# A change to a kernel

A Trainium2 kernel in raw Bass. Each change is traced through the code before it is run; then its result is given, and at the end why.

## The inputs

From the reference program:

~~~python
D_MODEL = 1024
BATCH = 1
SEQ = 256
DEPTH = 2
N_MIXERS = 2
N_MAMBA = (DEPTH + 1) // 2
N_MOBA = DEPTH // 2
SSM_EXPAND = 2
SSM_D_INNER = SSM_EXPAND * D_MODEL
SSM_HEAD_DIM = 64
SSM_HEADS = SSM_D_INNER // SSM_HEAD_DIM
SSM_GROUPS = 8
SSM_HEADS_PER_GROUP = SSM_HEADS // SSM_GROUPS
SSM_STATE = 128
SSM_CONV = 4
SSM_CHUNK = 256
SSM_CONV_DIM = SSM_D_INNER + 2 * SSM_GROUPS * SSM_STATE
SSM_IN_DIM = SSM_D_INNER + SSM_CONV_DIM + SSM_HEADS
ATTN_HEAD_DIM = 64
ATTN_HEADS = D_MODEL // ATTN_HEAD_DIM
MOBA_BLOCK = 256
MOBA_TOPK = 3
MOBA_Q_CHUNK = 16
ALIBI_MAX_BIAS = 8.0
D_FF = 2816
RMS_EPS = 1e-6
N_CONV_LAYERS = (DEPTH + N_MIXERS - 1) // N_MIXERS
N_NSA_LAYERS = DEPTH // N_MIXERS
CONV_WIDTH = 31
N_HEADS = 16
HEAD_DIM = 64
N_KV = 4
GROUP = N_HEADS // N_KV
ROT_DIM = HEAD_DIM // 4
ROPE_THETA = 500000.0
CMP_LEN = 32
CMP_STRIDE = 16
CMP_HIDDEN = 256
SEL_LEN = 64
SEL_TOPK = 16
WINDOW = 512
Q_BLOCK = 128
FFN_CONV_WIDTH = 3
EPS = 1e-6
PROJ_COLS = sum(PROJ_SIZES)
def setup_inputs(seed=0):
    out = dict(first_inputs(seed))
    for name, value in second_inputs(seed + 1).items():
        if name != "x":
            out[name + "_2"] = value
    return out
def setup_inputs(seed=0):
    import zlib
    import numpy as np
    out = dict(_drawn_inputs(seed))
    spreads = {}
    factors = {'ssm_conv_b': 6.036,
     'ssm_d': 4.882,
     'ssm_norm_w': 2.967,
     'conv_b_pw1_2': 3.838,
     'conv_ln_b_2': 4.021,
     'nsa_q_norm_2': 8.0,
     'nsa_kc_norm_2': 8.0,
     'nsa_ks_norm_2': 8.0,
     'nsa_kw_norm_2': 8.0,
     'nsa_pe_k_2': 8.0,
     'ffn_b_dw_2': 4.318}
    for name, (base, spread) in spreads.items():
        noise = np.random.default_rng([zlib.crc32(name.encode()), seed]).standard_normal(out[name].shape)
        drawn = base * np.exp(spread * noise) if base else spread * noise
        out[name] = __import__('jax').numpy.asarray(drawn.astype(out[name].dtype))
    for name, factor in factors.items():
        out[name] = (out[name] * factor).astype(out[name].dtype)
    return out
~~~

## The kernel

This version passes the check below. Parts that the changes do not touch are left out, as marked.

~~~python
from contextlib import ExitStack
import numpy as np
import concourse.bass as bass
from concourse import mybir
F32 = mybir.dt.float32
BF16 = mybir.dt.bfloat16
F32R = mybir.dt.float32r
ALU = mybir.AluOpType
ACT = mybir.ActivationFunctionType
AX_X = mybir.AxisListType.X
P = 128
L = 256
# ... lines 13 to 23 left out
HD = 64
# ... lines 25 to 36 left out
MOD_ORDER = list(range(8)) + list(range(12, 24)) + list(range(8, 12)) + list(range(24, 72))
# ... lines 38 to 40 left out
LAYERS = [("ffn0", FSLOTS), ("ssm", 24 + 8), ("ffn1", FSLOTS), ("ffn2", FSLOTS), ("moba", 12 + 4),
          ("ffn3", FSLOTS), ("conf", 8 + 4), ("cffn0", FSLOTS), ("nsa", 10 + 4 + 4), ("cffn1", FSLOTS)]
# ... lines 43 to 57 left out
SMALL = {"w_dt": 0, "w_gl": KD * SH, "ck2": KD * SH + KD * 48, "cv2": KD * SH + KD * 48 + 2 * HD}
# ... lines 59 to 99 left out
    def link(self, ins, behind=0):
# ... lines 101 to 103 left out
def build(nc, x_in, c_in, vec_in, small_in, con_in, mod_in, w_in, out):
    with ExitStack() as ctx:
# ... lines 106 to 202 left out
        HEAD_START = 2
        WOVEN = ((0, 1), (2,), (3,), (4,))
        Pb_nsa = [pairs_of(0, 2)[:, b] for b in range(2)] + Pb_h
# ... lines 206 to 217 left out
        vcmp = part(9872, 4, HD)
# ... lines 219 to 228 left out
        PC = part(5120, 4, L)
# ... lines 230 to 243 left out
        hidr = spare(5120, 2, 512)
# ... lines 245 to 287 left out
        gu = ctx.enter_context(nc.psum_tensor("gu", [P, 4, 512], F32))
        up, stat, misc = gu[:, 0:2, :], gu[:, 2, :], gu[:, 3, :]
# ... lines 290 to 322 left out
        stat_ready = sem("stat_ready")
        rcp_ready = sem("rcp_ready")
        spread_ready = sem("spread_ready")
        root_ready = sem("root_ready")
# ... lines 327 to 371 left out
        head_inv = sem("head_inv")
        head_spread = sem("head_spread")
        head_used = sem("head_used")
# ... lines 375 to 387 left out
        vcmp_done = sem("vcmp_done")
        vcmp_ready = sem("vcmp_ready")
# ... lines 390 to 393 left out
        cmp_turned = sem("cmp_turned")
        cmp_ready = sem("cmp_ready")
# ... lines 396 to 425 left out
        BARE_NORMS = ("ssm", "moba", "nsa")
# ... lines 427 to 429 left out
        TURN = {"ffn0": 0, "ssm": 0, "ffn1": 2, "ffn2": 2, "moba": 2, "ffn3": 0, "conf": 0, "cffn0": 0, "nsa": 0, "cffn1": 2}
# ... lines 431 to 441 left out
        def buffer_of(n0, s):
            if n0 == AT_SLOT["ssm"] and s < 24:
                return s % 2
            if n0 == AT_SLOT["nsa"]:
                s = SPLIT_NSA.index(s)
            return (s + TURN_AT[n0]) % 3
        def pairs_moba():
            for j in range(KD):
                yield dict(q=Q, k=K, v=V, kt=j, tile=j, vcol=[(2 * j + e) * HD for e in (0, 1)],
                           slope=[2.0 ** (-8.0 * (2 * j + e + 1) / AH) for e in (0, 1)], gate=None, first=True, last=True,
                           cmp=None)
        def pairs_nsa():
            for j in range(KD):
                h = j // 4 * 8 + j % 4
                g = h // 4
                for b, (k, vc) in enumerate(((KS, 0), (KW, 256))):
                    yield dict(q=QR, k=k, v=V_nsa, kt=g // 2, tile=j, vcol=[vc + (g + e) * HD for e in (0, 1)], slope=None,
                               gate=h * NB + 1 + b, first=b == 0, last=b == 1, cmp=(h % 4, g))
        @block.sync
        def _(sp):
# ... lines 462 to 509 left out
            n0, f0 = AT_SLOT["nsa"], FREE_AT["cffn1"] - 10
# ... lines 511 to 526 left out
        def _(pool):
# ... lines 528 to 531 left out
            def attention(units, base, Pb, out=None):
                def low(j):
                    pool.wait_ge(ohi_ready, base["o"] + j + 1)
                    pool.tensor_tensor(O_lo[:, j, :], O[:, j, :], O_hi[:, j, :].bitcast(F32), ALU.subtract).then_inc(h_ready, 1)
                units = list(units)
                per = len(units) // KD
                for u in range(len(units) + 1):
                    if u < len(units):
                        b = u % PBUF
                        pool.wait_ge(norm_ready, base["u"] + u + 1)
                        for tt, (c0, c1) in enumerate(((0, P), (P, TRI))):
                            ins = pool.tensor_tensor(Pb[b][:, :, c0:c1], Pb[b][:, :, c0:c1],
                                                     psum_[:, b, tt, :].unsqueeze(2).to_broadcast([P, 2, c1 - c0]),
                                                     ALU.mult)
                        ins.then_inc(p_ready, 1)
                    t = u - LAG - 3
                    if t >= 0 and (t + 1) % per == 0:
                        low(t // per)
                for j in range((len(units) - LAG - 2) // per, KD):
                    low(j)
# ... lines 552 to 612 left out
            def nsa(n0):
# ... lines 614 to 619 left out
                def blocks(c, src, swapped, pe_name, z):
                    pool.wait_ge(swap_landed[c], 32)
                    z5 = z[:, :, 0:60].rearrange("p l (a b n) -> p l a b n", a=2, b=2)
                    for par in range(2):
                        rows = slice(par * HD, (par + 1) * HD)
                        for g in range(4):
                            tok = (src if g % 2 == par else swapped)[rows, g // 2, :]
                            tok = bass.AP(tok.tensor, tok.offset + par, [list(tok.ap[0]), [2, 16], [16, NCMP]])
# ... lines 628 to 654 left out
                pool.memset(hidr, 0.0)
# ... lines 656 to 672 left out
            attention(pairs_moba(), UNITS["moba"], Pb_moba)
# ... lines 674 to 687 left out
            bare_add(9 * KD, nsa_square, ADDED * BARE_NORMS.index("nsa"))
            nsa(AT_SLOT["nsa"])
            attention(pairs_nsa(), UNITS["nsa"], Pb_nsa)
            ffn("cffn1")
        @block.tensor
        def _(pe):
            state = dict(h=0, free=0, sq=0, misc=0, split=-PLAIN_SLOTS, hid=0, rcp=0, conv=0)
# ... lines 695 to 698 left out
            def spread_root():
                state["rcp"] += 1
                pe.wait_ge(rcp_ready, state["rcp"])
                for tt in range(2):
                    ins = mm(stat[:, L + tt * P:L + (tt + 1) * P], rtok[:, tt:tt + 1].to_broadcast([P, P]), ident,
# ... lines 704 to 821 left out
            def misc_step(ins):
                ins.then_inc(misc_ready, 1)
                state["misc"] += 1
            def misc_wait():
                pe.wait_ge(misc_used, state["misc"])
            def ssm(n0):
                f0, s0 = state["free"], state["split"]
                def pair_of(n, it=0):
# ... lines 830 to 832 left out
                    for k in range(KD):
# ... lines 834 to 838 left out
                        for e in range(2):
                            ins = three(up[:, n % 2, e * L:(e + 1) * L], buffer_of(n0, n % 2),
# ... lines 841 to 852 left out
                for k in range(KD):
                    for i, (x, w) in enumerate(((H_hi_ssm, dtw_hi), (H_lo, dtw_hi), (H_hi_ssm, dtw_lo))):
                        ins = mm(misc[0:SH, 0:L], w[:, k, :], x[:, k, :], start=(k == 0 and i == 0),
# ... lines 856 to 858 left out
                misc_wait()
                for tt in range(2):
                    ins = pe.transpose(misc[:, L + tt * SH:L + (tt + 1) * SH], dt_rows[0:SH, tt * P:(tt + 1) * P],
# ... lines 862 to 865 left out
                misc_wait()
                tri0, tri1 = cs("tri", 0, L), cs("tri", L, TRI)
                mm(misc[:, 0:SH], tri0[:, 0:P], dta[:, 0, 0:SH], start=True, stop=True, skip_group_check=True)
                mm(misc[:, SH:2 * SH], tri0[:, P:L], dta[:, 0, 0:SH], start=True, stop=False, skip_group_check=True)
                mm(misc[:, SH:2 * SH], tri1, dta[:, 1, 0:SH], start=False, stop=True, skip_group_check=True)
                c0 = 2 * SH
                mm(misc[:, c0:c0 + L], dta[:, 0, :], tri0, start=True, stop=False, skip_group_check=True)
                mm(misc[:, c0 + P:c0 + L], dta[:, 1, :], tri1, start=False, stop=True, skip_group_check=True)
                mm(misc[:, c0 + L:c0 + TRI], dta[:, 0, :], tri0[:, P:L], start=True, stop=False, skip_group_check=True)
                misc_step(mm(misc[:, c0 + L:c0 + TRI], dta[:, 1, :], tri1, start=False, stop=True, skip_group_check=True))
# ... lines 876 to 885 left out
                def transpose_x(n):
                    if n >= 1:
                        pe.wait_ge(xt_used, n)
                    for tt in range(2):
                        for e in range(2):
                            ins = pe.transpose(misc[:, (2 * tt + e) * P:(2 * tt + e + 1) * P],
                                               XBC[:, 2 * n + e, tt * P:(tt + 1) * P], ident)
                    ins.then_inc(xt_ready, 1)
                def y(j):
# ... lines 895 to 897 left out
                    dst = [up[e * HD:(e + 1) * HD, j % 2, 0:L] for e in range(2)]
# ... lines 899 to 930 left out
                for m in range(KD):
# ... lines 932 to 940 left out
                    if m == 0:
                        pe.wait_ge(sqz_added, KI - 1)
                        for tt in range(2):
                            ins = mm(stat[:, tt:tt + 1], sqz[:, 0, tt * P:(tt + 1) * P], ones[:, 0:1], start=(tt == 0),
# ... lines 945 to 948 left out
            def score(a, u, base):
                both = ((0, slice(0, HD)), (1, slice(HD, P)))
                if u >= 1:
                    pe.wait_ge(mask_done, base["u"] + u)
                for e, rows in both:
                    mm(acc[:, e, 0:P], a["q"][rows, a["tile"], 0:P], a["k"][rows, a["kt"], 0:P], start=True,
                       stop=True, skip_group_check=True)
                for e, rows in both:
                    ins = mm(acc[:, e, P:TRI], a["q"][rows, a["tile"], P:L], a["k"][rows, a["kt"], :],
                             start=False, stop=True, skip_group_check=True)
                ins.then_inc(score_ready, 1)
            def attention(units, base, Pb, started=0, weave=None):
                units = list(units)
                n = len(units)
                both = ((0, slice(0, HD)), (1, slice(HD, P)))
                for u in range(started, n + LAG + 1):
                    if u < n:
                        score(units[u], u, base)
# ... lines 967 to 980 left out
                    if u >= LAG + 1:
                        t = u - LAG - 1
                        a = units[t]
                        if t == 0 and a["cmp"] is None:
                            pe.wait_ge(pair_free, state["free"])
                        if t == 0 and a["cmp"] is not None:
                            pe.wait_ge(cmp_ready, 1)
# ... lines 988 to 990 left out
                        dst = [up[rows, a["tile"] % 2, 0:L] for e, rows in both]
                        compressed = a["cmp"] is not None and a["first"]
                        if compressed:
                            r, g = a["cmp"]
                            for e, _ in both:
                                mm(dst[e], vcmp[32 * r:32 * r + 32, g + e, :], PC[32 * r:32 * r + 32, g + e, :],
# ... lines 997 to 1006 left out
                    if weave is not None and u >= n:
# ... lines 1008 to 1010 left out
            def bare_sums(done):
                state["sq"] += KD
                for m in (0, *range(1 + ADDED, KD)):
# ... lines 1014 to 1017 left out
                    for tt in range(2):
                        ins = mm(stat[:, tt:tt + 1], H[:, m, tt * P:(tt + 1) * P], ones[:, 0:1],
# ... lines 1020 to 1034 left out
            def moba(n0):
                s0, f0 = state["split"], state["free"]
                units = list(pairs_moba())
                for s in range(12):
# ... lines 1039 to 1044 left out
                    bank, hi, lo = up[:, (f0 + s) % 2, :], w_hi[b], w_lo[b]
# ... lines 1046 to 1058 left out
                    if 12 - HEAD_START <= s + 1 < 12:
                        u = s + 1 - (12 - HEAD_START)
                        score(units[u], u, UNITS["moba"])
# ... lines 1062 to 1072 left out
                attention(units, UNITS["moba"], Pb_moba, HEAD_START, weave)
                project_parts(n0, 12, O_hi, O_lo, done=sum(len(w) for w in WOVEN), ahead=2)
            def conformer(n0):
                s0 = state["split"]
                banks = (gu[:, 0, :], gu[:, 1, :], gu[:, 3, :], acc[:, 3, :])
                def sums():
                    state["sq"] += KD
                    for m in range(KD):
                        pe.wait_ge(sq_ready, state["sq"] - KD + m + 1)
                        for tt in range(2):
                            ins = mm(stat[:, 2 * tt:2 * tt + 2], early(m)[:, tt * P:(tt + 1) * P], fg2[:, m, :],
                                     start=(m == 0 and tt == 0), stop=(m == KD - 1), skip_group_check=True)
                    ins.then_inc(stat_ready, 1)
                def spread_both():
                    state["rcp"] += 1
                    pe.wait_ge(rcp_ready, state["rcp"])
                    for dst, r in ((stat[:, L:2 * L], rtok), (acc[:, 2, 0:L], rt1)):
# ... lines 1090 to 1151 left out
                for m in (0, 1, 2, 3, 4, 6):
# ... lines 1153 to 1156 left out
                    for tt in range(2):
                        ins = mm(stat[:, tt * P:(tt + 1) * P], H[:, m, tt * P:(tt + 1) * P], ones[:, 0:P],
# ... lines 1159 to 1174 left out
                            if 8 + j in SPLIT_CONF:
                                ins = three(dst, buffer_of(n0, 8 + j), cols, CV_hi[:, k, :], CV_lo[:, k, :],
                                            start=(k == 0 and e == 0), stop=(k == KD - 1))
                            else:
                                ins = mm(dst, w[:, cols], CV[:, k, :], start=(k == 0 and e == 0), stop=(k == KD - 1),
                                         skip_group_check=True)
                    ins.then_inc(slot_done, 1)
                state["split"] += len(SPLIT_CONF)
# ... lines 1183 to 1189 stand in the diff
                    b = buffer_of(n0, s)
                    bank, hi, lo = up[:, state["free"] % 2, :], w_hi[b], w_lo[b]
                    for k in range(KD):
                        if s == 0:
                            state["h"] += 1
# ... lines 1195 to 1200 stand in the diff
                                    a, b = x[:, k, e * P:(e + 1) * P], w[:, k * L:(k + 1) * L]
                                else:
                                    a, b = w[:, k * L + e * P:k * L + (e + 1) * P], x[:, k, :]
                                ins = mm(bank[:, e * L:(e + 1) * L], a, b, start=(k == 0 and e == 0 and i == 0),
                                         stop=(k == KD - 1 and i == 2), skip_group_check=True)
                    ins.then_inc(slot_done, 1)
                    state["free"] += 1
                def sums():
                    state["sq"] += KD
                    for m in (0, *range(1 + ADDED, KD)):
                        if m == 0:
                            pe.wait_ge(bare_added, ADDED * (BARE_NORMS.index("nsa") + 1))
                        else:
                            pe.wait_ge(sq_ready, state["sq"] - KD + m + 1)
                        for tt in range(2):
                            ins = mm(stat[:, tt:tt + 1], nsa_square(m)[:, tt * P:(tt + 1) * P], ones[:, 0:1],
                                     start=(m == 0 and tt == 0), stop=(m == KD - 1), skip_group_check=True)
                    ins.then_inc(stat_ready, 1)
                def head_sums(j):
                    state["sq"] += 1
                    pe.wait_ge(sq_ready, state["sq"])
                    for i in (2 * j, 2 * j + 1):
                        for tt in range(2):
# ... lines 1224 to 1231 stand in the diff
                    if j == 1:
                        pe.wait_ge(hidv_ready, 1)
                    if j == 4:
                        pe.wait_ge(head_used, 4)
                    for e in range(2):
                        for tt in range(2):
                            c = 8 * j + 4 * e + 2 * tt
                            ins = pe.transpose(acc[:, j if j < 4 else j - 2, e * L + tt * P:e * L + (tt + 1) * P],
                                               inv_rep[:, c * HD:(c + 2) * HD], ident)
                    ins.then_inc(head_spread, 1)
# ... lines 1242 to 1260 left out
                w2 = [small[:, SMALL[second]:SMALL[second] + 2 * HD].rearrange("p (k n) -> p k n", k=2)
                      for second in ("ck2", "cv2")]
                project(0)
                sums()
                project(1)
                pe.wait_ge(split_ready, s0)
                misc_wait()
                for k in range(KD):
                    for i, (x, w) in enumerate(((H_hi_nsa, wgl_hi), (H_lo, wgl_hi), (H_hi_nsa, wgl_lo))):
                        ins = mm(misc[0:48, 0:L], w[:, k, :], x[:, k, :], start=(k == 0 and i == 0),
                                 stop=(k == KD - 1 and i == 2), skip_group_check=True)
                misc_step(ins)
                project(2)
                misc_wait()
                for tt in range(2):
                    ins = pe.transpose(misc[:, L + tt * 48:L + (tt + 1) * 48], gate_rows[0:48, tt * P:(tt + 1) * P],
                                       ident[0:48, 0:48])
                misc_step(ins)
                project(3)
                head_sums(0)
                compress(4, 0)
                head_sums(1)
                project(6)
                turn_compressed(4, 0)
                project(7)
                pe.wait_ge(hidk_ready, 1)
                hk = hidc.rearrange("p m (a b n) -> p m a b n", a=2, b=2)
                for par in range(2):
                    for m in range(2):
                        ins = mm(acc[par * HD:(par + 1) * HD, 2, 0:30], w2[0][:, m, :], hk[:, m, :, par, :],
                                 start=(m == 0), stop=(m == 1), skip_group_check=True)
                ins.then_inc(kcmp_done, 1)
                head_sums(2)
                compress(8, 1)
                pe.wait_ge(kcsq_ready, 1)
                mm(acc[:, 2, 0:30], cs("block", 0, P), sqb[:, 0:30], start=True, stop=True,
                   skip_group_check=True).then_inc(kcsum_ready, 1)
                head_sums(3)
                project(10)
                turn_compressed(8, 1)
# ... lines 1301 to 1306 stand in the diff
                        ins = mm(stat[:, L + g * HD:L + (g + 1) * HD], hidr[:, m, g * P:(g + 1) * P], w2[1][:, m, :],
                                 start=(g == 0 and m == 0), stop=(m == 1), skip_group_check=True)
                ins.then_inc(vcmp_done, 1)
                pe.wait_ge(head_used, 4)
                pe.wait_ge(kdiag_ready, 1)
                for tt in range(2):
                    for j in range(KD):
                        ins = mm(acc[:, tt, j * HD:(j + 1) * HD], Q[:, j, tt * P:(tt + 1) * P],
                                 kdiag[:, (j // 4) * HD:(j // 4 + 1) * HD], start=(j == 0), stop=True,
# ... lines 1316 to 1327 stand in the diff
                    for tt in range(2):
# ... lines 1329 to 1336 stand in the diff
            ffn("ffn0")
            ssm(AT_SLOT["ssm"])
            ffn("ffn1")
            ffn("ffn2")
            moba(AT_SLOT["moba"])
            ffn("ffn3")
            conformer(AT_SLOT["conf"])
            ffn("cffn0")
            nsa(AT_SLOT["nsa"])
            ffn("cffn1")
        @block.scalar
        def _(act):
            state = dict(x=0, h=0, xn=0, stat=0, free=0, hid=0, silu=0, dwc=0, misc=0, aux_v=0, mod=0, spread=0)
            order = Chain(act, s_done)
            def root_row():
                state["stat"] += 1
                act.wait_ge(stat_ready, state["stat"])
                act.activation(row, acc[:, 3, 0:L], ACT.Sqrt, scale=1.0 / D, bias=eps[:, 0:1]).then_inc(row_root, 1)
            def root(width, bank=stat, step=1):
                state["stat"] += 1
                state["spread"] += 1
                act.wait_ge(stat_ready, state["stat"])
# ... lines 1359 to 1375 left out
            def high(n0, s, it=0, done=None):
                n = n0 + s
                if done is not None:
# ... lines 1379 to 1402 left out
            def ffn(n0, conv=False):
# ... lines 1404 to 1406 left out
                def after(s, it):
                    f = hidden_tile(s)
                    if f is not None:
# ... lines 1410 to 1419 left out
                    if f is not None:
# ... lines 1421 to 1446 left out
            def ssm(n0):
# ... lines 1448 to 1458 left out
                def lead(s):
                    act.wait_ge(slot_done, n0 + s + 1)
                    for t in range(2):
                        c = 2 * (s - BARE) + t
                        ins = act.activation(XBC[:, c, :], up[:, s % 2, t * L:(t + 1) * L], ACT.Identity,
# ... lines 1464 to 1490 left out
                for s in range(BARE, 24):
# ... lines 1492 to 1496 left out
                    else:
# ... lines 1498 to 1500 left out
                        act.activation(Z[:, 2 * (s - 16):2 * (s - 16) + 2, :], up[:, s % 2, :].rearrange("p (a t) -> p a t", a=2),
# ... lines 1502 to 1510 left out
                    if c == RING + 2:
                        act.wait_ge(misc_ready, 3)
                        act.activation(cum_r[:, :], misc[:, 2 * SH:2 * SH + TRI], ACT.Copy).then_inc(aux_s, 1)
# ... lines 1514 to 1543 left out
            def raise_scores(u, base, Pb):
                act.wait_ge(max_ready, base["u"] + u + 1)
                b = u % PBUF
                for e in range(2):
                    for tt, (c0, c1) in enumerate(((0, P), (P, TRI))):
                        ins = act.activation(Pb[b][:, e, c0:c1], Pb[b][:, e, c0:c1], ACT.Exp,
                                             bias=nmax[:, b, tt, e:e + 1], accum_out=psum_[:, b, tt, e:e + 1])
                ins.then_inc(pexp_ready, 1)
            def attention(units, base, Pb, out=None, started=0):
                n = len(list(units))
                per = n // KD
                def high_out(j):
                    act.wait_ge(o_taken, base["o"] + j + 1)
                    act.activation(O_hi[:, j, :], O[:, j, :], ACT.Copy).then_inc(ohi_ready, 1)
                for u in range(started, n + LAG):
                    if u >= LAG:
                        t = u - LAG
                        act.wait_ge(t_done, base["u"] + t + 1)
                        if t >= 2:
                            act.wait_ge(o_done, base["u"] + t - 1)
                        act.activation(PT[:, t % 2, :, :], acc[:, 2:4, 0:TRI], ACT.Copy).then_inc(pt_ready, 1)
                    if u < n:
                        raise_scores(u, base, Pb)
                    if u >= n and out is not None:
                        high(out, 14 + u - n, done=out + 12 + u - n)
                    t = u - LAG - 3
                    if t >= 0 and (t + 1) % per == 0:
                        high_out(t // per)
                for j in range((n - 3) // per, KD):
                    high_out(j)
            def evacuate(n, dst, scale=1.0):
                act.wait_ge(slot_done, n + 1)
                act.activation(dst, up[:, state["free"] % 2, :].rearrange("p (a t) -> p a t", a=2), ACT.Copy,
# ... lines 1577 to 1588 left out
            def bare_row(n0):
# ... lines 1590 to 1592 left out
                act.wait_ge(spread_ready, state["spread"])
                act.activation(row, stat[:, L:2 * L], ACT.Copy).then_inc(bare_factor, 1)
# ... lines 1595 to 1606 left out
            def moba(n0):
# ... lines 1608 to 1623 left out
                for j in range(BARE, 12):
# ... lines 1625 to 1629 left out
                    if 12 - HEAD_START <= j + 1 < 12:
                        raise_scores(j + 1 - (12 - HEAD_START), UNITS["moba"], Pb_moba)
                attention(pairs_moba(), UNITS["moba"], Pb_moba, started=HEAD_START)
# ... lines 1633 to 1652 left out
            def conformer(n0):
                high(n0, 2)
                state["stat"] += 1
                act.wait_ge(stat_ready, state["stat"])
                act.activation(rt1[:, :], stat[:, 0:4:2], ACT.Sqrt, scale=1.0 / D, bias=eps[:, 0:1]).then_inc(root_ready, 1)
                act.wait_ge(moment_ready, 1)
                act.activation(rtok[:, :], moment[:, :], ACT.Sqrt, scale=1.0 / D, bias=eps[:, 0:1]).then_inc(root_ready, 1)
                for m in range(KD):
                    if m == 4:
                        state["spread"] += 1
                        act.wait_ge(spread_ready, state["spread"])
                        act.activation(row, stat[:, L:2 * L], ACT.Copy).then_inc(factor_ready, 1)
# ... lines 1665 to 1710 left out
            def nsa(n0):
                base = UNITS["misc_at_nsa"]
# ... lines 1713 to 1719 left out
                def values(n, c):
                    act.wait_ge(slot_done, n + 1)
                    for tt in range(2):
                        ins = act.activation(V_nsa[:, tt, c:c + L], up[:, state["free"] % 2, tt * L:(tt + 1) * L], ACT.Copy,
# ... lines 1724 to 1726 left out
                def head_root(c0, c1):
                    state["stat"] += 1
                    act.wait_ge(stat_ready, state["stat"])
                    act.activation(inv12[:, c0:c1], stat[:, c0:c1], ACT.Sqrt, scale=1.0 / HD,
                                   bias=eps[:, 0:1]).then_inc(root_ready, 1)
                hc = hidc.rearrange("p m n -> p (m n)")
                root(D)
                act.wait_ge(spread_ready, state["spread"])
                act.activation(row2, stat[:, L:2 * L], ACT.Copy).then_inc(factor_ready, 1)
# ... lines 1736 to 1739 left out
                act.activation(gate_rows[0:48, :], misc[0:48, 0:L], ACT.Copy).then_inc(misc_used, 1)
                act.wait_ge(misc_ready, base + 2)
                for tt in range(2):
                    ins = act.activation(gates[:, tt, :], misc[:, L + tt * 48:L + (tt + 1) * 48], ACT.Sigmoid,
# ... lines 1744 to 1759 left out
                split(12)
                act.wait_ge(kcsum_ready, 1)
                act.activation(kroot[:, 0:30], acc[:, 2, 0:30], ACT.Sqrt, scale=1.0 / HD,
                               bias=eps[:, 0:1]).then_inc(kcroot_ready, 1)
                act.wait_ge(slot_done, n0 + 10)
                act.activation(hid_rows, acc[:, 1, 0:L], ACT.Copy).then_inc(hidrow_ready, 1)
                head_root(0, 32)
# ... lines 1767 to 1780 stand in the diff
            act.activation(cact[:, :], cact[:, :], ACT.Silu).then_inc(cact_ready, 1)
            act.wait_ge(setup_done, 4)
            def gated_ffn(name):
                high(AT_SLOT[name], 0)
                high(AT_SLOT[name], 1)
                enter_ffn(name, lambda m: modsc[:, m:m + 1], mod=True)
                ffn(AT_SLOT[name])
# ... lines 1788 to 1816 left out
            high(AT_SLOT["nsa"], 0)
            high(AT_SLOT["nsa"], 1)
            enter_nsa()
            nsa(AT_SLOT["nsa"])
            plain_ffn("cffn1", 1)
        @block.vector
        def _(dve):
            state = dict(row=0, root=0, free=0, silu=0, misc=0, mod=0, down=0, aux_s=3, split=-PLAIN_SLOTS, hid=0, raw=0, rcp=0,
# ... lines 1825 to 1828 left out
            def low(n0, s, it=0, nth=None):
                n, b = n0 + s, buffer_of(n0, s)
                dve.wait_ge(hi_ready, state["split"] + (s if nth is None else nth) + 1 + it * 6)
# ... lines 1832 to 1904 left out
            def update_ffn(n0, how, then=None, enter=None, scale=None, parts=(Hs_hi, Hs_lo)):
# ... lines 1906 to 1915 left out
                if then == AT_SLOT["nsa"]:
# ... lines 1917 to 1920 left out
                if enter is not None:
                    mod_vectors(enter, 1.0 if parts[1] is Hm_lo else 0.5, shifted=True, parts=parts)
                    scale = mod_scale
                if then is not None:
                    low(then, 0)
                for m in range(KD):
# ... lines 1927 to 1932 left out
                    if scale is not None:
                        if m % 2:
                            low_x((m - 1, m), scale, *parts)
                if scale is not None:
# ... lines 1937 to 1950 left out
            def ffn(n0, i=None, then=None, mod=None, how=None, enter=None, scale=None, parts=(Hs_hi, Hs_lo)):
                if n0:
                    low(n0, 2)
                links = 0 if i is None else 8
                def after(s, it):
# ... lines 1956 to 1958 left out
                    if f is not None:
                        o, a, b = act_buf[:, f % 2, :], cp[:, f % 2, 0, 0:L], cp[:, f % 2, 1, 0:L]
                        if i is not None:
# ... lines 1962 to 1976 left out
                    if f is not None:
                        dve.wait_ge(silu_ready, state["silu"] + f + 1 + it * 4)
                        if i is not None:
# ... lines 1980 to 1984 left out
                    if mod is not None and s in FOLD_AT and not isinstance(it, int):
# ... lines 1986 to 1990 left out
                    if f is not None:
# ... lines 1992 to 2011 left out
            def misc_wait():
                state["misc"] += 1
                dve.wait_ge(misc_ready, state["misc"])
            def ssm(n0):
# ... lines 2016 to 2019 left out
                def step_front():
                    misc_wait()
                    link(dve.tensor_tensor(v, misc[:, L:L + 2 * SH].rearrange("p (a h) -> p a h", a=2),
# ... lines 2023 to 2056 left out
                for s in range(BARE, 24):
                    c = s - BARE
                    if c == 2:
                        misc_wait()
                        dve.tensor_copy(dt_rows[0:SH, :], misc[0:SH, 0:L]).then_inc(misc_used, 1)
# ... lines 2062 to 2065 left out
                    if c < 16:
                        dve.wait_ge(lead_ready, c + 1)
                        for tap in range(1, 4):
                            for t in range(2):
                                o = XBC[:, 2 * c + t, tap:L]
                                ins = dve.scalar_tensor_tensor(out=o, in0=up[:, s % 2, t * L:(t + 1) * L - tap],
# ... lines 2072 to 2088 left out
                    if c == RING + 2:
                        misc_wait()
                        dve.wait_ge(aux_s, 4)
                        dve.tensor_scalar(nacT.rearrange("p a h -> p (a h)"), misc[:, 0:2 * SH], -1.0, None, ALU.mult)
                        dve.tensor_tensor(cum_r[SH:2 * SH, :], misc[SH:2 * SH, 2 * SH:2 * SH + TRI],
# ... lines 2094 to 2103 left out
                def scale_x(n):
                    dve.wait_ge(xt_ready, n + 1)
                    dve.tensor_tensor(
                        XT[:, :, n * L:(n + 1) * L].rearrange("p a (h c) -> p a h c", c=HD),
                        misc[:, :].rearrange("p (a h c) -> p a h c", a=2, c=HD),
                        dtT[:, 0:2, 4 * n:4 * n + 4].unsqueeze(3).to_broadcast([P, 2, 4, HD]),
                        ALU.mult).then_inc(xt_used, 1)
                def skip(m):
# ... lines 2112 to 2114 left out
                    dve.scalar_tensor_tensor(out=Yt[:, m % YBUF, :], in0=XBC[:, m, :], scalar=v1("ssm_d", m),
                                             in1=up[:, m % 2, 0:L], op0=ALU.mult, op1=ALU.add).then_inc(y_free, 1)
# ... lines 2117 to 2147 left out
                link(dve.tensor_copy(row, stat[:, L:2 * L]))
# ... lines 2149 to 2169 left out
            def normalise(a, t, base):
                b = t % PBUF
                dve.wait_ge(pexp_ready, base["u"] + t + 1)
                ins = dve.reciprocal(psum_[:, b], psum_[:, b])
                if a["gate"] is not None:
                    link(ins)
                    c = a["gate"]
                    ins = dve.tensor_tensor(psum_[:, b], psum_[:, b], gates[:, :, c:c + 4 * NB + 1:4 * NB], ALU.mult)
                ins.then_inc(norm_ready, 1)
            def mask(a, u, base, Pb):
                b = u % PBUF
                dve.wait_ge(score_ready, base["u"] + u + 1)
                if u >= PBUF:
                    dve.wait_ge(t_done, base["u"] + u - PBUF + 1)
                if a["slope"] is not None:
                    for e in range(2):
                        ins = dve.scalar_tensor_tensor(out=Pb[b][:, e, :], in0=cs("dist", 0, TRI),
                                                       scalar=a["slope"][e], in1=acc[:, e, 0:TRI], op0=ALU.mult,
                                                       op1=ALU.add)
                else:
                    ins = dve.tensor_tensor(Pb[b], acc[:, 0:2, 0:TRI],
                                            cs("mask_qk", 0, TRI).unsqueeze(1).to_broadcast([P, 2, TRI]), ALU.add)
                ins.then_inc(mask_done, 1)
                dve.wait_ge(mask_done, base["u"] + u + 1)
                dve.tensor_reduce(nmax[:, b, 0, :], Pb[b][:, :, 0:P], AX_X, ALU.max, negate=True)
                dve.tensor_reduce(nmax[:, b, 1, :], Pb[b][:, :, P:TRI], AX_X, ALU.max,
                                  negate=True).then_inc(max_ready, 1)
            def attention(units, base, Pb, out=None, started=0):
                units = list(units)
                n = len(units)
                def take(t):
                    a = units[t]
                    if a["last"]:
                        dve.wait_ge(o_done, base["u"] + t + 1)
                        dve.tensor_copy(O[:, a["tile"], :], up[:, a["tile"] % 2, 0:L]).then_inc(o_taken, 1)
                for u in range(started, n + LAG + 2):
# ... lines 2206 to 2215 stand in the diff
                        take(u - LAG - 2)
                    if n <= u < n + 3 and out is not None:
                        low(out, 14 + u - n, nth=SPLIT_NSA.index(14 + u - n))
            def bare_root():
                state["root"] += 1
                dve.wait_ge(root_ready, state["root"])
                dve.reciprocal(rtok[:, :], rtok[:, :]).then_inc(rcp_ready, 1)
                state["rcp"] += 1
# ... lines 2224 to 2229 left out
            def bare_norm(hi, behind=None):
# ... lines 2231 to 2235 left out
                for m in range(KD):
# ... lines 2237 to 2242 left out
                    if behind is not None and m in behind:
                        behind[m]()
            def moba(n0):
# ... lines 2246 to 2254 left out
                units = list(pairs_moba())
                for s in range(5, 14):
                    u = s - (14 - HEAD_START)
                    if u >= 0:
                        mask(units[u], u, UNITS["moba"], Pb_moba)
                    if u >= 1:
                        normalise(units[u - 1], u - 1, UNITS["moba"])
# ... lines 2262 to 2265 left out
                attention(units, UNITS["moba"], Pb_moba, started=HEAD_START)
# ... lines 2267 to 2271 left out
            def conformer(n0):
# ... lines 2273 to 2278 left out
                dve.tensor_tensor(moment[:, :], moment[:, :], stat[:, 1:4:2], ALU.mult).then_inc(moment_ready, 1)
# ... lines 2280 to 2348 left out
                for m in range(KD):
                    dve.tensor_tensor(CV[:, m, :], CV[:, m, :], stat[:, L:2 * L], ALU.mult).then_inc(xn_ready, 1)
# ... lines 2351 to 2358 left out
            def nsa(n0):
                def split(s):
                    low(n0, s, nth=SPLIT_NSA.index(s))
                state["misc"] = UNITS["misc_at_nsa"] + 2
                state["sq"] += 6
                gains = ["q_norm"] * 4 + ["ks_norm", "kw_norm"]
                def inverses(n0, n1):
                    c = sorted(HEAD_ORDER[n0:n1])
                    cols = slice(8 * c[0], 8 * c[-1] + 8)
                    state["root"] += 1
                    dve.wait_ge(root_ready, state["root"])
                    link(dve.reciprocal(inv12[:, cols], inv12[:, cols]))
                    for j in HEAD_ORDER[n0:n1]:
                        dve.tensor_scalar(inv_rep[:, 8 * j * HD:8 * (j + 1) * HD].rearrange("p (c d) -> p c d", c=8),
                                          inv12[:, 8 * j:8 * j + 8].unsqueeze(2).to_broadcast([P, 8, HD]),
                                          HD ** -0.5 if j < 4 else 1.0, None, ALU.mult).then_inc(head_inv, 1)
                def head_norm_pair(n):
                    j = HEAD_ORDER[n]
                    dve.wait_ge(head_spread, n + 1)
                    dve.wait_ge(turned, max(4, j + 1))
                    inv = acc[:, j if j < 4 else j - 2, :].rearrange("p (a t) -> p a t", a=2)
                    v = QR[:, 2 * j:2 * j + 2, :] if j < 4 else (KS, KW)[j - 4]
                    ins = dve.tensor_tensor(v, v, inv, ALU.mult)
                    if j < 4:
                        v = Q[:, 2 * j:2 * j + 2, :]
                        ins = dve.scalar_tensor_tensor(out=v, in0=v, scalar=v1(gains[j]), in1=inv, op0=ALU.mult,
                                                       op1=ALU.mult)
                    ins.then_inc(head_used, 1)
                def take(i, s, dst):
# ... lines 2388 to 2390 left out
                    dve.tensor_tensor(dst, up[:, i % 2, :].rearrange("p (a t) -> p a t", a=2),
# ... lines 2392 to 2425 left out
                inverses(0, 4)
                take(6, 10, KS)
                dve.wait_ge(hidv_ready, 1)
                hr = hidr.rearrange("p m (g r n) -> p m g r n", g=4, r=4)
                hc = hidc.rearrange("p m (g n) -> p m g n", g=4)
                for m in range(2):
                    for g in range(4):
                        ins = dve.tensor_copy(hr[:, m, g, :, 0:NCMP],
                                              hc[:, m, g, :].unsqueeze(1).to_broadcast([P, 4, NCMP]))
                ins.then_inc(hidr_ready, 1)
                for n in range(4):
# ... lines 2437 to 2442 stand in the diff
                p3 = pc.rearrange("p a (h n) -> p a h n", n=32)
                for tt in range(2):
                    add = cs("cmp_add", tt * 32, tt * 32 + NCMP).unsqueeze(1).unsqueeze(1).to_broadcast([P, 2, 4, NCMP])
                    for half in range(2):
                        link(dve.tensor_tensor(
                            p3[:, tt].rearrange("p (a b r) n -> p a b r n", a=2, b=2)[:, :, half, :, 0:NCMP],
                            acc[:, tt, :].rearrange("p (a r b n) -> p a r b n", a=2, r=4, b=2)[:, :, :, half, 0:NCMP],
                            add, ALU.add))
                    link(dve.tensor_reduce(st32[:, 0, tt * AH:(tt + 1) * AH], p3[:, tt, :, 0:NCMP], AX_X, ALU.max))
                    ins = dve.tensor_tensor(
                        p3[:, tt, :, 0:NCMP], p3[:, tt, :, 0:NCMP],
                        st32[:, 0, tt * AH:(tt + 1) * AH].unsqueeze(2).to_broadcast([P, AH, NCMP]), ALU.subtract)
# ... lines 2455 to 2460 stand in the diff
                    link(dve.tensor_tensor(p3[:, tt], p3[:, tt], one, ALU.mult))
                    link(dve.tensor_reduce(st32[:, 0, tt * AH:(tt + 1) * AH], p3[:, tt], AX_X, ALU.add))
                link(dve.tensor_scalar(st32[:, 0, :], st32[:, 0, :], 1e-30, None, ALU.max))
                link(dve.reciprocal(st32[:, 0, :], st32[:, 0, :]))
                g3 = gates.rearrange("p a (h b) -> p a h b", b=NB)[:, :, :, 0]
                link(dve.tensor_tensor(st32[:, 0, :].rearrange("p (a h) -> p a h", a=2),
                                       st32[:, 0, :].rearrange("p (a h) -> p a h", a=2), g3, ALU.mult))
                for tt in range(2):
                    ins = dve.tensor_tensor(
# ... lines 2470 to 2480 stand in the diff
            dve.memset(ones[:, :], 1.0).then_inc(setup_done, 1)
            dve.memset(eps[:, :], EPS).then_inc(setup_done, 1)
            dve.memset(per_d[:, :], 1.0 / D).then_inc(setup_done, 1)
            dve.memset(zeros[:, :], 0.0).then_inc(setup_done, 1)
            dve.wait_ge(cact_ready, 1)
            for i in range(GATE_SLOT):
                fold(0, i)
# ... lines 2488 to 2516 left out
            ffn(AT_SLOT["cffn0"], i=0, then=AT_SLOT["nsa"], how="plain", scale=lambda m: v1("mix_g", KD + m),
                parts=(H_hi_nsa, H_lo))
            nsa(AT_SLOT["nsa"])
            ffn(AT_SLOT["cffn1"], i=1, how="plain")
XR = {"end": 10 * KD}
UNITS = {
    "moba": dict(u=0, o=0),
    "nsa": dict(u=KD, o=KD),
    "misc_at_nsa": 3,
}
def kernel(x, c, norm_g, mod_w, mod_b, ffn_w_gate, ffn_w_up, ffn_w_down, ssm_w_in, ssm_conv_w, ssm_conv_b,
# ... lines 2528 to 2591 left out
    stream = {
# ... lines 2593 to 2600 left out
        "nsa": nsa_slots(1, 2) + nsa_q[0:2] + wide(ktiles(nsa_ck_w1_2[0]), P) + nsa_q[2:4] + wide(ktiles(nsa_cv_w1_2[0]), P)
# ... lines 2602 to 2619 left out
~~~

## The check

Each version is built for the chip and then run in the instruction-level simulator with its race detector on. The run must end, and the outputs must be finite and agree with the reference within bounds. A version can fail by a data race, a semaphore race, a deadlock, NaN or inf, wrong values, a read of memory that it has not written, or a refusal by the build. The simulator fills memory that was never written with NaN and refuses most reads of bytes that still belong to an earlier tile. The race detector takes semaphore waits and drains, with what follows from them, as order. Queue order serves between TensorE's matmuls and transposes, except in the row-tile case below; on another engine it does not order a compute instruction's write after an earlier compute instruction's read, whatever the distance. It also counts as data races, when nothing orders them, two engines on one PSUM bank and 32-partition quadrant, reads included; two matmuls from different row tiles of one tiling mode into one bank and quadrant; and two Pool instructions in which different Q7 cores both read or both write the same 16 partitions, the cores being counted from each operand's start partition. A wait on an engine's compute instruction covers its earlier compute instructions. Most reads of SBUF or PSUM bytes last written under another tensor's name are refused, padding included.

## Change 1, to the kernel above

~~~diff
--- before.py
+++ after.py
@@ -1183,7 +1183,8 @@
             def nsa(n0):
                 qk = [(0, Q), (2, Q), (4, Q), (6, Q), (0, KS), (0, KW)]
                 f0, s0 = state["free"], state["split"] + 1
-                def project(s, values=False):
+                units = list(pairs_nsa())
+                def project(s, values=False, within={}):
                     pe.wait_ge(split_ready, s0 + SPLIT_NSA.index(s) + 1)
                     if SPLIT_NSA.index(s) >= 2:
                         pe.wait_ge(pair_free, state["free"] - 1)
@@ -1195,6 +1196,8 @@
                             pe.wait_ge(h_ready, state["h"])
                         if s == 1 and k == 3:
                             spread_root()
+                        if k in within:
+                            within[k]()
                         for e in range(2):
                             for i, (w, x) in enumerate(((hi, H_hi_nsa), (hi, H_lo), (lo, H_hi_nsa))):
                                 if values:
@@ -1224,8 +1227,11 @@
                             c = 4 * i + 2 * tt
                             ins = mm(stat[:, c:c + 2], sq12[:, i, tt * P:(tt + 1) * P], cs("block", 0, P)[:, 0:P:HD],
                                      start=(c == 0), stop=True, skip_group_check=True)
-                    if j in (3, 5):
+                    if j in (3, 4, 5):
                         ins.then_inc(stat_ready, 1)
+                def first_scores(u):
+                    pe.wait_ge(head_used, 5 + u)
+                    score(units[u], u, UNITS["nsa"])
                 def spread(n):
                     j = HEAD_ORDER[n]
                     pe.wait_ge(head_inv, n + 1)
@@ -1301,6 +1307,7 @@
                 for n in range(4):
                     spread(n)
                 project(11)
+                head_sums(4)
                 pe.wait_ge(hidr_ready, 1)
                 for g in range(4):
                     for m in range(2):
@@ -1316,12 +1323,10 @@
                                  skip_group_check=True)
                 ins.then_inc(cmp_scored, 1)
                 pe.wait_ge(vcmp_ready, 1)
-                head_sums(4)
-                project(12, values=True)
-                head_sums(5)
-                project(13, values=True)
+                project(12, values=True, within={4: lambda: head_sums(5)})
                 spread(4)
-                spread(5)
+                project(13, values=True, within={1: lambda: spread(5), 4: lambda: first_scores(0),
+                                                 7: lambda: first_scores(1)})
                 pe.wait_ge(pair_free, state["free"])
                 pe.wait_ge(cmp_shared, 1)
                 for g in range(4):
@@ -1329,8 +1334,7 @@
                         ins = pe.transpose(up[:, g // 2, ((g % 2) * 2 + tt) * P:((g % 2) * 2 + tt + 1) * P],
                                            pc[:, tt, g * P:(g + 1) * P], ident)
                 ins.then_inc(cmp_turned, 1)
-                pe.wait_ge(head_used, 6)
-                attention(pairs_nsa(), UNITS["nsa"], Pb_nsa)
+                attention(units, UNITS["nsa"], Pb_nsa, HEAD_START)
                 state["split"] = s0 + SPLIT_NSA.index(14)
                 project_parts(n0, 14, O_hi, O_lo)
             pe.wait_ge(setup_done, 4)
@@ -1767,14 +1771,17 @@
                 act.wait_ge(hid_turned, 2)
                 act.activation(hc, acc[:, 1, L:L + 120], ACT.Silu).then_inc(hidv_ready, 1)
                 square(4)
+                head_root(32, 40)
                 split(13)
                 square(5)
+                head_root(40, 48)
                 act.wait_ge(cmp_shifted, 1)
                 act.activation(pc, pc, ACT.Exp).then_inc(cmp_raised, 1)
                 values(n0 + 12, 0)
-                head_root(32, 48)
+                raise_scores(0, UNITS["nsa"], Pb_nsa)
                 values(n0 + 13, L)
-                attention(pairs_nsa(), UNITS["nsa"], Pb_nsa, out=n0)
+                raise_scores(1, UNITS["nsa"], Pb_nsa)
+                attention(pairs_nsa(), UNITS["nsa"], Pb_nsa, out=n0, started=HEAD_START)
                 split(17)
                 state["h"] += KD
             act.wait_ge(c_landed, 16)
@@ -2206,10 +2213,6 @@
                     if u < n:
                         a = units[u]
                         mask(a, u, base, Pb)
-                        if u == 1 and a["cmp"] is not None:
-                            dve.wait_ge(cmp_turned, 1)
-                            dve.tensor_copy(PC.rearrange("p g t -> p (g t)"),
-                                            up[:, :, :].rearrange("p a t -> p (a t)")).then_inc(cmp_ready, 1)
                     if 1 <= u <= n:
                         normalise(units[u - 1], u - 1, base)
                     if u >= LAG + 2:
@@ -2437,6 +2440,7 @@
                     head_norm_pair(n)
                 split(13)
                 take(7, 11, KW)
+                inverses(4, 5)
                 dve.wait_ge(vcmp_done, 1)
                 dve.tensor_copy(vcmp.rearrange("p g c -> p (g c)"), stat[:, L:2 * L]).then_inc(vcmp_ready, 1)
                 dve.wait_ge(cmp_scored, 1)
@@ -2455,6 +2459,8 @@
                     if tt == 0:
                         link(ins)
                 ins.then_inc(cmp_shifted, 1)
+                head_norm_pair(4)
+                inverses(5, 6)
                 dve.wait_ge(cmp_raised, 1)
                 for tt in range(2):
                     one = cs("cmp_one", tt * 32, tt * 32 + 32).unsqueeze(1).to_broadcast([P, AH, 32])
@@ -2470,11 +2476,16 @@
                         p3[:, tt], p3[:, tt],
                         st32[:, 0, tt * AH:(tt + 1) * AH].unsqueeze(2).to_broadcast([P, AH, 32]), ALU.mult)
                 ins.then_inc(cmp_shared, 1)
-                inverses(4, 6)
-                head_norm_pair(4)
                 head_norm_pair(5)
                 state["free"] += 10
-                attention(pairs_nsa(), UNITS["nsa"], Pb_nsa, out=n0)
+                units = list(pairs_nsa())
+                mask(units[0], 0, UNITS["nsa"], Pb_nsa)
+                mask(units[1], 1, UNITS["nsa"], Pb_nsa)
+                normalise(units[0], 0, UNITS["nsa"])
+                dve.wait_ge(cmp_turned, 1)
+                dve.tensor_copy(PC.rearrange("p g t -> p (g t)"),
+                                up[:, :, :].rearrange("p a t -> p (a t)")).then_inc(cmp_ready, 1)
+                attention(units, UNITS["nsa"], Pb_nsa, out=n0, started=HEAD_START)
                 split(17)
                 state["split"] += len(SPLIT_NSA)
                 update_slots(n0 + 14, 2, "plain", AT_SLOT["cffn1"], ffn_gain(1))
~~~

### Trace

1. Hunks.
- TensorE `nsa`: adds `units`; `project` runs `within[k]()` inside the k loop.
- `head_sums`: `stat_ready` is also incremented at j=4.
- New `first_scores(u)`: waits `head_used` ≥ 5+u, then `score` into `acc` banks 0 and 1.
- `head_sums(4)` moves to just after `project(11)`; it writes `stat[:, 32:40]`.
- `head_sums(5)` goes inside project 12 (k=4); `spread(4)` follows; `spread(5)`, `first_scores(0)` and `first_scores(1)` go inside project 13 (k=1, 4, 7).
- `pe.wait_ge(head_used, 6)` is removed; attention starts at u=2.
- ScalarE: `head_root(32, 48)` becomes `(32, 40)` after `square(4)` and `(40, 48)` after `square(5)`; `raise_scores` 0 and 1 go around `values(n0 + 13, L)`.
- VectorE: the `PC` copy leaves `attention`; `inverses(4, 5)` moves before the `vcmp` copy; `head_norm_pair(4)` and `inverses(5, 6)` move before the `cmp_raised` wait; masks 0 and 1, normalise 0 and the `PC` copy precede attention.

2. Counters. `stat_ready` gains one increment (j=4) and ScalarE gains one `head_root`, hence one `state["stat"]` step. `root_ready` gains one increment and VectorE one `inverses` call. `head_inv` and `head_used` still reach 6. The counts balance.

3. The `stat` bank (`gu[:, 2, :]`). `head_sums(4)` covers i=8, 9, so c = 32, 34, 36, 38 and the columns are 32:40, on all four quadrants. The last matmul increments `stat_ready`. TensorE then runs:
`pe.wait_ge(hidr_ready, 1)`
`mm(stat[:, L + g * HD:L + (g + 1) * HD], hidr[...], w2[1][...])` for g=0..3, columns 256:512 of the same bank.
ScalarE's `head_root(32, 40)` waits on `stat_ready` and reads `stat[:, 32:40]`. Is that read ordered against the `vcmp` matmuls?

4. TensorE side. Its only wait between `head_sums(4)` and those matmuls is `hidr_ready`. VectorE increments it after `take(6, 10, KS)` and `dve.wait_ge(hidv_ready, 1)`. On ScalarE, `hidv_ready` comes from the Silu, which stands before `square(4)` and so before `head_root(32, 40)`. The wait therefore covers nothing of the root read.

5. ScalarE side. Before the read its last printed wait is on `stat_ready` from `head_sums(4)`, which precedes the `vcmp` matmuls; it never waits on `vcmp_done`. The body of `square` is left out. However, `head_sums(4)` waits on `sq_ready` before its matmuls on `sq12`, and `square(4)` stands before the root read, so a wait on `vcmp_done` inside `square(4)` would stall TensorE if it is that producer. Neither direction has an edge. A ScalarE read and TensorE writes meet on one bank and the same quadrants. The Trainium skill, "PSUM — Partial Sum Buffer", states that two engines on one bank and quadrant collide even on disjoint columns. The check counts this as a data race. In the old code `head_root(32, 48)` followed `head_sums(5)`, which stood after `pe.wait_ge(vcmp_ready, 1)`; that order is gone for j=4.

6. VectorE's copy of `stat[:, L:2 * L]` against the same root read. `inverses(4, 5)` waits on `root_ready` from `head_root(32, 40)` and stands before the copy, which also waits on `vcmp_done`. This pair is ordered. `head_sums(5)` runs after `pe.wait_ge(vcmp_ready, 1)`, which carries both the copy and the root read, so its writes to 40:48 are covered. `head_root(40, 48)` follows it through `stat_ready`.

7. Accumulation flags. `head_sums(4)` has `start=(c == 0)`, false for c ≥ 32. In the old order the `vcmp` group's `start=(g == 0 and m == 0)` cleared the bank's bits first. Now the latest printed start on that bank is `head_sums(0)` at c=0, which clears the whole bank; heads 1 to 3 set only columns 8:32. Columns 32:40 stay clear and get overwritten. `compress` and `turn_compressed` are left out, so a write there cannot be excluded. `head_sums(5)` follows the `vcmp` start, so 40:48 are clear. `head_sums(5)`, `spread(5)` and the scores go to banks other than `up`, so the open groups of projects 12 and 13 keep their bits.

8. Deadlock, up to project 12. `head_sums(4)` needs `square(4)`, which follows the Silu on `hid_turned` 2; `turn_compressed(8, 1)` is issued earlier. `inverses(4, 5)` needs root (32, 40), which needs `head_sums(4)`; VectorE has posted `hidr_ready` before it. ScalarE now blocks at `head_root(32, 40)` ahead of `split(13)`. VectorE's `split(13)` waits on `hi_ready` from that split and sits after `head_norm_pair(0..3)`. TensorE reaches `head_sums(4)` after `project(11)`, whose `split_ready` index depends on `SPLIT_NSA`, which is left out; a split issued after `square(4)` is slot 13, not 11. `head_sums(5)` needs `square(5)`, after `split(13)`, whose waits are left out.

9. Deadlock, project 12 onward. ScalarE's `head_root(40, 48)` precedes the `pc` Exp and needs project 12 at k=4, which needs `vcmp_ready`; VectorE posts that before `cmp_shifted`. `spread(4)` needs `head_inv` 5 and `head_used` 4, both posted earlier. `head_norm_pair(4)` needs `head_spread` 5, after project 12. `spread(5)` needs `inverses(5, 6)`, which follows. `first_scores(0)` needs `head_used` 5. `first_scores(1)` needs `head_used` 6, after `cmp_shared`, which needs the Exp and stands behind `head_norm_pair(4)` and `inverses(5, 6)`, and `mask_done` base+1 from mask 0, which follows `score_ready` base+1. The transposes need `pair_free` from `values(n0 + 13, L)`, after `raise_scores(0)`, which needs `max_ready` from mask 0. `normalise(0)` needs `pexp_ready` base+1; then the `PC` copy waits on `cmp_turned`. No cycle appears among the printed lines.

10. `acc` banks 0 and 1. `cmp_scored` writes them; VectorE reads them before `cmp_shifted`. `head_norm_pair(4)` now stands after those reads, and a wait on its instruction covers them, so `head_used` ≥ 5 orders score 0. Score 0 reads `QR` and `KS`, normalised by then if `HEAD_ORDER[4]` is 4; that list is left out. Score 1 reads `KW` after `head_used` 6. Spreads 4 and 5 write banks 2 and 3 after `head_used` 4.

11. `inv12` and `inv_rep`. The new calls touch columns 32:40 and 40:48, disjoint from 0:32, each behind `root_ready` and `head_inv`.

12. `Pb_nsa` buffers 0 and 1 are `pairs_of(0, 2)`, now written by masks earlier relative to project 13. The bytes they share are left out. `up` is read by the `PC` copy after `cmp_turned`, and TensorE's output matmuls still wait on `cmp_ready`.

13. Weighing. The counters balance and no cycle was found. The unordered pair of steps 3 to 5 rests on printed lines, holds on every schedule, and comes before the unresolved points of steps 7 and 12 could show in the outputs. The forecast is a PSUM bank data race on `stat` between `head_root(32, 40)` and the `vcmp` matmuls.

Verdict before the run: it fails with a data race (chance of passing: 6 in 100).

### Result

The version failed with a data race.

~~~text
PsumBankConflict: PSUM bank conflict (core 0): Activation READ(gu) and the earlier PE WRITE(gu) both use PSUM bank 6, partitions 0-31, and nothing orders them: the earlier instruction is PE instruction #11498 and engine Activation is only synchronized with PE instructions through #11490.
Prior Instruction I-7586 :  PE Matmult out=[dt.float32@gu_set+1472:[[2048, 128], [1, 64]]] in=[dt.float32@small_set+832:[[896, 128], [1, 64]], dt.float32@mring_set+6016:[[6144, 128], [1, 128]]] start_tensor_calc=False stop_tensor_calc=True tile_size=(128, 128) tile_position=(0, 0)  update:S[vcmp_done]++1
Current Instruction I-10799 : ACT Activation wait:S[stat_ready]>=13 out=[dt.float32@arena_set+11432:[[24000, 128], [1, 8]]] in=[dt.float32@gu_set+1056:[[2048, 128], [1, 8]], dt.float32@eps_set:[[1, 128], [1, 1]], 0.015625, 0] func=ActivationFunctionType.Sqrt  update:S[root_ready]++1
~~~

## Trying a fix

Steps 3 to 5 found it: the Activation read at `gu_set+1056` is `head_root(32, 40)`, on `stat_ready` ≥ 13; PE #11498 is the last `vcmp` matmul. ScalarE knows PE only through #11490. Moving `head_sums(4)` behind those matmuls makes `stat_ready` cover them.

~~~diff
--- before.py
+++ after.py
@@ -1308,5 +1308,4 @@
                     spread(n)
                 project(11)
-                head_sums(4)
                 pe.wait_ge(hidr_ready, 1)
                 for g in range(4):
@@ -1315,4 +1314,5 @@
                                  start=(g == 0 and m == 0), stop=(m == 1), skip_group_check=True)
                 ins.then_inc(vcmp_done, 1)
+                head_sums(4)
                 pe.wait_ge(head_used, 4)
                 pe.wait_ge(kdiag_ready, 1)
~~~

The root read now follows the `vcmp` matmuls through `stat_ready`. VectorE's copy still follows `inverses(4, 5)`, hence the root read and `head_sums(4)`. The `vcmp` start again clears bits for columns 32:40, and no count changes. `hidr_ready` is posted before VectorE needs the root, so no cycle arises. Remaining risk: the early masks and scores use buffers and `HEAD_ORDER` that are left out, where a second fault could have been hidden. Chance of passing: 83 in 100.

The patched version passed the check.

The run confirms that, in the simulator, the read on `stat` is now ordered and no second fault shows; the patched version was not run on a chip. The patch cures the fault. It gives up only the place of `head_sums(4)` ahead of the `hidr_ready` wait and the `vcmp` matmuls; the split of the roots and the early scores stay. The forecast's remaining risk rested on left-out lines.

## Why change 1 failed

The rule comes from the message and the Trainium skill, "PSUM — Partial Sum Buffer": two engines may not use one bank and quadrant unordered, even on disjoint columns. Before the change, `head_root(32, 48)` followed `head_sums(5)`, behind `pe.wait_ge(vcmp_ready, 1)`, and so came after the `vcmp` matmuls. By that page, an overlap on a chip raises `PSUM_COLLISION` and can give the reader wrong data (not run).

The trace in hindsight. Steps 3 to 5 decided it and named the pair that the message reports. Step 5 argued about the left-out body of `square`; the message shows that no covering wait exists. Step 9 assumed that `values` posts `pair_free`, a left-out line, and step 10 made what score 0 reads depend on `HEAD_ORDER[4]` being 4, in a list that is left out. The doubt of step 7 about stale bits in columns 32:40 was not tested: the patched version puts the `vcmp` start ahead of `head_sums(4)` again. Apart from that move it keeps the order behind steps 8 to 10 and 12, so in the simulator the doubts about a cycle through `SPLIT_NSA` and about the bytes of `pairs_of(0, 2)` did not become faults. The trace named no second fault.

To carry over. When a matmul group and the read it releases are moved earlier, list the accesses of engines other than the reader to the same PSUM bank and quadrants, whatever the columns, and find an order, by semaphore waits or drains, between each of them and that read.
